# A change to a kernel

A Trainium2 kernel in raw Bass. Each change is traced through the code before it is run; then its result is given, and at the end why.

## The inputs

From the reference program:

~~~python
D_MODEL = 2048
BATCH = 1
SEQ = 256
DEPTH = 2
DEC_BATCH = 8
DEC_SEQ = 8
PAST_LEN = 2048
PAGE_SIZE = 128
MIX_WIDTH = D_MODEL
SB_HEAD_DIM = 64
SB_WIDTH = MIX_WIDTH // 4
SB_HEADS = SB_WIDTH // SB_HEAD_DIM
SB_BLOCK = 128
SB_BIAS_NEAR = -4.0
SB_BIAS_FAR = -10.0
SSD_HEAD_DIM = 64
SSD_WIDTH = MIX_WIDTH // 2
SSD_HEADS = SSD_WIDTH // SSD_HEAD_DIM
SSD_GROUPS = 2
SSD_STATE = 128
SSD_CONV = 4
SSD_CHUNK = 128
SSD_CONV_DIM = SSD_WIDTH + 2 * SSD_GROUPS * SSD_STATE
POOL_WIDTH = MIX_WIDTH - SB_WIDTH - SSD_WIDTH
POOL_WINDOWS = (2, 4, 8, 16)
POOL_GROUPS = len(POOL_WINDOWS)
POOL_GROUP_DIM = POOL_WIDTH // POOL_GROUPS
POOL_HIST = max(POOL_WINDOWS) - 1
D_FF = ((8 * D_MODEL // 3 + 255) // 256) * 256
FFN_CONV = 3
RMS_EPS = 1e-6
SPLITS = (SB_WIDTH, 2 * SB_WIDTH, 3 * SB_WIDTH,
          3 * SB_WIDTH + SSD_WIDTH,
          3 * SB_WIDTH + SSD_WIDTH + SSD_CONV_DIM,
          3 * SB_WIDTH + SSD_WIDTH + SSD_CONV_DIM + SSD_HEADS)
~~~

The reference program's inputs, by name, type and shape:

~~~text
x_prompt: float32 [1, 256, 2048]
x_sample: float32 [8, 8, 2048]
cache_k: float32 [2, 160, 128, 8, 64]
cache_v: float32 [2, 160, 128, 8, 64]
page_table: int32 [8, 16]
state_ssm: float32 [2, 8, 16, 64, 128]
state_ssm_conv: float32 [2, 8, 3, 1536]
state_pool: float32 [2, 8, 15, 512]
state_ffn_conv: float32 [2, 8, 2, 5632]
norm1: float32 [2, 2048]
w_in: float32 [2, 2048, 4624]
sb_bias: float32 [2, 8]
ssd_conv_w: float32 [2, 4, 1536]
ssd_conv_b: float32 [2, 1536]
dt_bias: float32 [2, 16]
a_log: float32 [2, 16]
d_skip: float32 [2, 16]
ssd_norm: float32 [2, 1024]
pool_w: float32 [2, 4, 128, 128]
pool_scale: float32 [2, 512]
w_out: float32 [2, 2048, 2048]
norm2: float32 [2, 2048]
w_gate: float32 [2, 2048, 5632]
w_up: float32 [2, 2048, 5632]
ffn_conv_w: float32 [2, 3, 5632]
ffn_conv_b: float32 [2, 5632]
w_down: float32 [2, 5632, 2048]
final_norm: float32 [2048]
~~~

## The kernel

This version passes the check below. Parts that the changes do not touch are left out, as marked.

~~~python
import concourse.bass as bass
from concourse import mybir
from collections import namedtuple
from contextlib import ExitStack
F32 = mybir.dt.float32
F32R = mybir.dt.float32r
I32 = mybir.dt.int32
ALU = mybir.AluOpType
ACT = mybir.ActivationFunctionType
AX = mybir.AxisListType
ds = bass.ds
P = 128
D = 2048
DEPTH = 2
SEQ = 256
NB = 8
NT = 8
# ... lines 18 to 20 left out
SAMP = NB * NT
TOK = SEQ + SAMP
KT = D // P
SBW = 512
SBH = 8
SBT = SBW // P
# ... lines 27 to 56 left out
PAIRS = NB // 2
CHUNKS = 4 * PAIRS
CPAGES = 4
RING = 8
# ... lines 61 to 64 left out
MIX = {0: ("b", 0), 1: ("x", 0, 0), 2: ("x", 0, 1), 3: ("cum", 0), 4: ("dec",), 5: ("ctail", 0),
# ... lines 66 to 80 left out
SLOT = {step: slot for slot, step in MIX.items()}
# ... lines 82 to 87 left out
K_ID, K_GE, K_LE, K_ONE, K_NEG, K_SLE, K_SONE, K_SNEG, K_CNT, K_SEQ, K_HEAD, K_TOK, NCON = (
# ... lines 89 to 91 left out
def build(nc, a, o):
    with ExitStack() as ctx:
# ... lines 94 to 105 left out
        def sem(name):
            return ctx.enter_context(nc.semaphore(name))
        x = sb("x", [P, KT, TOK])
        hh_at = at[0]
        hh = sb("hh", [P, KT, TOK], F32R)
        hl_at = at[0]
        hl = sb("hl", [P, KT, TOK], F32R)
# ... lines 113 to 123 left out
        neg_m = sb("neg_m", [P, PAIRS * SAMP])
# ... lines 125 to 132 left out
        hb = sb("hb", [P, 1])
# ... lines 134 to 156 left out
        sn = sb_at("sn", [P, PAIRS * SAMP], F32, wdt_at + 2048)
# ... lines 158 to 161 left out
        qp = sb_at("qp", [P, PAIRS, 2, SBT, 32], F32, raw_at + 20480)
# ... lines 163 to 185 left out
        def layer_views(l):
# ... lines 187 to 189 left out
            hi, lo = ((hh, hl), (ah, al))[l % 2]
            qkv = at_("qkv", [P, 3 * SBT, TOK], r2)
            return Views(
                hh=hi, hl=lo, qkv=qkv, q=qkv[:, 0:SBT, :], k=qkv[:, SBT:2 * SBT, :], v=qkv[:, 2 * SBT:3 * SBT, :],
# ... lines 194 to 200 left out
                k_tok=at_("k_tok", [P, 3, SBW], r1 + 5120),
                rn=at_("rn", [P, PAIRS * SAMP], r2),
                an=at_("an", [P, PAIRS * SAMP], r2 + 1024),
                kT=[at_("kT0", [P, SBT, 512], r1 + 25600), kT1],
                wz=at_("wz", [P, 2, CPAGES, SBT, 32], r1 + 33792),
                lq=at_("lq", [P, 512], r1 + 37888),
                zn=at_("zn", [P, PAIRS * SAMP], r1 + 39936),
# ... lines 208 to 218 left out
                csS=at_("csS", [P, SSH, SAMP], r2 + 10240),
                cbm=at_("cbm", [P, NG, P], r2 + 14336),
                bm=at_("bm", [SAMP, 2, NG * NS], r2),
# ... lines 222 to 234 left out
        ps = [ctx.enter_context(nc.psum_tensor(f"ps{i}", [P, 512], F32)) for i in range(8)]
        ident = con[:, K_ID:K_ID + P]
# ... lines 237 to 239 left out
        at_stage = {n: sem(f"{n}_at_stage") for n in ("pe", "act", "dve", "pool")}
        raw_loaded = [sem(f"raw_loaded{i}") for i in range(4)]
        hi_done, lo_done, unit_done, group_out = sem("hi_done"), sem("lo_done"), sem("unit_done"), sem("group_out")
        conv_done, silu_done, part_ready = sem("conv_done"), sem("silu_done"), sem("part_ready")
        con_loaded = sem("con_loaded")
        pages_loaded, first_loaded, first_T, first_out = (sem("pages_loaded"), sem("first_loaded"), sem("first_T"),
                                                          sem("first_out"))
        last_T, last_out, last_stored, root_taken = sem("last_T"), sem("last_out"), sem("last_stored"), sem("root_taken")
        par_loaded, rows_loaded, rows_T, par_out = sem("par_loaded"), sem("rows_loaded"), sem("rows_T"), sem("par_out")
        frow_loaded, frow_T = sem("frow_loaded"), sem("frow_T")
# ... lines 250 to 255 stand in the diff
            sem("z_mm"), sem("z_out"), sem("z_log"), sem("z_sp"), sem("s_mm"), sem("z_arg"), sem("z_w"))
        o_mm, o_out, o_hi = sem("o_mm"), sem("o_out"), sem("o_hi")
        qk_ready, v_ready = sem("qk_ready"), sem("v_ready")
        k_loaded = [sem(f"k_loaded{i}") for i in range(RING)]
        v_loaded, v_used = [sem(f"v_loaded{i}") for i in range(RING)], sem("v_used")
        k_T = sem("k_T")
        kT_out = {"act": sem("kT_out_act"), "dve": sem("kT_out_dve")}
        n_mm, n_in, n_log, n_arg, n_w, n_T, n_out = (sem("n_mm"), sem("n_in"), sem("n_log"), sem("n_arg"), sem("n_w"),
                                                     sem("n_T"), sem("n_out"))
        q_mm, q_abs, q_log, q_arg, q_w, w_T, w_out = (sem("q_mm"), sem("q_abs"), sem("q_log"), sem("q_arg"), sem("q_w"),
                                                      sem("w_T"), sem("w_out"))
        p_masked, p_fold, p_high, p_low = sem("p_masked"), sem("p_fold"), sem("p_high"), sem("p_low")
        dt_abs, dt_log, cend_sum, cend_exp = sem("dt_abs"), sem("dt_log"), sem("cend_sum"), sem("cend_exp")
        sel_loaded, poolw_loaded = sem("sel_loaded"), sem("poolw_loaded")
        mix_mm, mix_read = [sem(f"mix_mm{i}") for i in range(2)], [sem(f"mix_read{i}") for i in range(2)]
        blk_exp, blk_xw, c_min, c_exp, c_w = sem("blk_exp"), sem("blk_xw"), sem("c_min"), sem("c_exp"), sem("c_w")
        ptail_in, p_diff, p_hi = sem("ptail_in"), sem("p_diff"), sem("p_hi")
        y_sq, y_sq_s, y_ms, y_root, y_normed, y_high = (
            sem("y_sq"), sem("y_sq_s"), sem("y_ms"), sem("y_root"), sem("y_normed"), sem("y_high"))
        s_loaded, s_stored = [sem(f"s_loaded{i}") for i in range(4)], [sem(f"s_stored{i}") for i in range(4)]
        s_decayed, s_bm, snew_stored = sem("s_decayed"), sem("s_bm"), sem("snew_stored")
        tail_stored, ftail_T, ftail_out = sem("tail_stored"), sem("ftail_T"), sem("ftail_out")
        passed = sem("passed")
# ... lines 279 to 313 left out
        def tokens(blk):
            return (blk * P, P) if blk < 2 else (SEQ, SAMP)
# ... lines 316 to 318 left out
        def _(sync):
# ... lines 320 to 332 left out
            for l in range(DEPTH):
# ... lines 334 to 350 left out
                for q in range(CHUNKS):
                    for k in range(RING):
                        slot = RING * (q - 1) + k
                        if q == 0:
                            sync.wait_ge(lo_done, (l * BODIES + B_XP + 1) * 8 + 2 * (k // 4) + 2)
                        else:
                            sync.wait_ge(k_T, l * (CHUNKS * 8) + (slot + 1))
# ... lines 358 to 395 left out
        def _(pool):
# ... lines 397 to 429 left out
            for l in range(DEPTH):
# ... lines 431 to 434 left out
                pool.wait_ge(k_tok_out, l * 3 + 3)
                pool.wait_ge(v_tok_out, l * 3 + 3)
                for name, src in (("k", k_tok), ("v", v_tok)):
                    pool.dma_start(o[f"new_{name}_prompt"][l, 0].rearrange("(c p) h d -> p c (h d)", p=P),
                                   src[:, 0:2, :]).then_inc(kv_stored, 16)
                    pool.dma_start(o[f"new_{name}_sample"][l].rearrange("b t h d -> (b t) (h d)"),
                                   src[0:SAMP, 2, :]).then_inc(kv_stored, 16)
# ... lines 442 to 449 left out
                def pooled(g):
# ... lines 451 to 467 left out
                    pool.tensor_tensor(news, news, xps[:, g, :, PH:], ALU.subtract).then_inc(p_diff, 1)
# ... lines 469 to 490 left out
                def gate(blk):
# ... lines 492 to 498 left out
                    pool.tensor_tensor(z[:, 0:4, cols], z[:, 0:4, cols], z[:, 4:8, cols], ALU.add).then_inc(y_sq, 1)
# ... lines 500 to 520 left out
                pool.wait_ge(kv_stored, l * 64 + 64)
                for qn in range(CHUNKS + 3):
                    for k in range(8):
                        slot = 8 * qn + k
# ... lines 525 to 583 left out
            pool.dma_start(o["y_sample"].rearrange("b t d -> (b t) d"), xout[0:SAMP, 2, :]).then_inc(last_stored, 16)
            pool.wait_ge(last_stored, 32)
        @block.scalar
        def _(act):
# ... lines 588 to 631 left out
            def log1p_exp(ap):
                act.activation(ap, ap, ACT.Exp, scale=-1.0)
                act.drain()
                return act.activation(ap, ap, ACT.Ln, bias=1.0)
# ... lines 636 to 639 left out
            for t in range(KT):
                plane_high(views[0].hh[:, t, :], t, C_N1)
            for l in range(DEPTH):
                (hh, hl, sb_qkv, q, k, v, z, v_tok, hbuf, za, prow, plrow, crow, k_tok, rn, an, kT, wz, lq, zn, rz, wq, o_rows,
# ... lines 644 to 652 left out
                def head_logs(n):
                    act.wait_ge(z_out, l * 8 + n + 1)
                    act.activation(za[:, n % 2, :], hbuf[:, n % 4, :], ACT.Abs)
                    act.drain()
                    log1p_exp(za[:, n % 2, :]).then_inc(z_log, 1)
                def head_weights(n):
                    act.wait_ge(z_arg, l * 8 + n + 1)
                    act.activation(hbuf[:, n % 4, :], hbuf[:, n % 4, :], ACT.Exp).then_inc(z_w, 1)
                def heads(u):
                    if u == 7:
                        act.wait_ge(dt_abs, l + 1)
                        act.activation(dtb[:, 1:2], dtb[:, 1:2], ACT.Exp)
                        log1p_exp(dtT[:, 1, :]).then_inc(dt_log, 1)
                    if u == 11:
                        act.wait_ge(cend_sum, l + 1)
                        act.activation(cend[:], cend[:], ACT.Exp).then_inc(cend_exp, 1)
# ... lines 669 to 672 left out
                left = side_bodies(l, B_QKV, 3, (None, lambda: norm_root(l * 2 + 1)), None, heads, 2 if l else 0)
                left = side_bodies(l, B_XBC, 3, left, silu_xbc, heads)
                left = side_bodies(l, B_Z, 2, left, silu_z, heads)
                left = side_bodies(l, B_XP, 1, left, None, heads)
# ... lines 677 to 688 stand in the diff
                                   ).then_inc(n_out, 1)
                def key_copy(q, k):
                    act.wait_ge(k_T, l * (CHUNKS * 8) + (8 * q + k + 1))
                    if q and k % 4 == 0:
                        act.wait_ge(q_mm, l * GROUPS + (2 * q + k // 4 - 1))
                    act.activation(kT[k // 4][:, :, P * (k % 4):P * (k % 4) + P],
                                   ps[4][:].rearrange("p (j s) -> p j s", j=SBT), ACT.Copy).then_inc(kT_out["act"], 1)
                def chunk_logs(q):
# ... lines 697 to 699 left out
                    act.activation(lq[:], ps[q % 2][:], ACT.Abs, bias=hb[:]).then_inc(q_abs, 1)
                    act.drain()
                    log1p_exp(lq[:]).then_inc(q_log, 1)
                def chunk_weights(q):
                    act.wait_ge(q_arg, l * CHUNKS + (q + 1))
                    act.activation(wq[:], wq[:], ACT.Exp).then_inc(q_w, 1)
                def weights_out(q):
# ... lines 707 to 712 stand in the diff
                                            ACT.Copy)
                    mm.then_inc(w_out, 1)
                def pair_high(pi):
                    act.wait_ge(p_fold, l * PAIRS + pi + 1)
                    act.activation(hh[:, 0:SBT, SEQ + 16 * pi:SEQ + 16 * pi + 16],
                                   ps[2][:, 0:64].rearrange("p (j t) -> p j t", j=SBT), ACT.Copy).then_inc(p_high, 1)
                def step(s):
# ... lines 720 to 730 left out
                    elif kind == "pool":
                        written(act, l, *MIX[s])
                        act.activation(hh[:, SBT + SST + at[0], :], bank[:, 0:TOK], ACT.Copy,
                                       scale=par[:, C_PS + at[0]:C_PS + at[0] + 1]).then_inc(p_hi, 1)
                    elif kind == "T":
# ... lines 736 to 740 left out
                def exponentials(blk, j):
# ... lines 742 to 744 left out
                    for i in range(4):
                        mm = act.activation(seg[n % 4][0:T, i, 0:T], seg[n % 4][0:T, i, 0:T], ACT.Exp,
                                            bias=tk[0:T, 2, 4 * j + i:4 * j + i + 1])
                    mm.then_inc(c_exp, 1)
                    if blk:
                        dst = cs[j][:] if blk == 1 else csS[:, 4 * j:4 * j + 4, :]
                        act.activation(dst, bank[:, 0:4 * T].rearrange("p (h t) -> p h t", h=4), ACT.Exp
                                       ).then_inc(mix_read[b], 1)
                def blk_ends(blk):
                    T = tokens(blk)[1]
                    read(act, l, "cum", blk)
                    act.activation(tk[0:T, 3, :], tk[0:T, 3, :], ACT.Exp).then_inc(blk_exp, 1)
                def norm_y(s):
                    if s == SLOT["sum", 1] + 1:
                        act.wait_ge(y_ms, l + 1)
                        act.activation(rstd[:], rstd[:], ACT.Sqrt).then_inc(y_root, 1)
                    t = s - (SLOT["sum", 1] + 4)
                    if 0 <= t < SST:
                        act.wait_ge(y_normed, l * SST + t + 1)
                        act.activation(y_hi[:, t, :], y[:, t, :], ACT.Copy).then_inc(y_high, 1)
                for qn in range(CHUNKS + 3):
# ... lines 766 to 772 stand in the diff
                        if k == 6 and 1 <= qn <= CHUNKS:
                            chunk_weights(qn - 1)
                        step(8 * qn + k)
                        if MIX.get(8 * qn + k - 1, ("",))[0] == "c":
                            exponentials(*MIX[8 * qn + k - 1][1:])
                        for blk in range(3):
                            if 8 * qn + k == SLOT["cum", blk] + 1:
# ... lines 780 to 809 left out
                def next_planes(i, g):
# ... lines 811 to 814 left out
                    for t in (4 * i + 2 * g, 4 * i + 2 * g + 1):
                        plane_high(views[l + 1].hh[:, t, :], t, C_N1)
# ... lines 817 to 825 left out
        def _(pe):
            def products(l, base, n, planes, half=8, between=None, ready=None, side=None, swap=0):
                hi, lo = planes
                def one(b, between=None, ready=None):
                    g0 = (l * BODIES + b)
                    for s in range(4):
# ... lines 832 to 835 left out
                        for h in range(2):
                            pe.wait_ge(lo_done, g0 * 8 + (2 * s + h + 9))
                            for kk in range(h * half // 2, (h + 1) * half // 2):
                                if ready and s < 2:
                                    ready((s % 2) * half + kk)
                                for t in range(2):
                                    row = (s % 2 ^ swap) * half + kk
                                    out = ps[2 * (s // 2) + t][:, 0:TOK]
                                    w = slice(t * P, t * P + P)
# ... lines 845 to 884 left out
            pe.transpose(ps[7][:, 0:KT], frows[:], ident[0:KT, 0:KT]).then_inc(first_T, 1)
# ... lines 886 to 896 left out
            for l in range(DEPTH):
# ... lines 898 to 907 left out
                def histories():
# ... lines 909 to 913 left out
                    for t in range(PLT):
                        mm = pe.transpose(ps[6][:, t * 120:t * 120 + 120], plrow[:, t * P:(t + 1) * P],
                                          ident[0:120, 0:120])
                    mm.then_inc(rows_T, 1)
                def dt_product():
                    pe.wait_ge(wdt_ready, l + 1)
                    for t in range(KT):
                        pe.matmul(ps[4][0:SSH, 0:TOK], wdt_hi[:, t, :], hh[:, t, :], start=(t == 0), stop=False)
                        pe.matmul(ps[4][0:SSH, 0:TOK], wdt_hi[:, t, :], hl[:, t, :], start=False, stop=False)
                        mm = pe.matmul(ps[4][0:SSH, 0:TOK], wdt_lo[:, t, :], hh[:, t, :], start=False,
# ... lines 924 to 933 left out
                def head_z(n):
# ... lines 935 to 937 left out
                    r, b = slice(DH * (n % 2), DH * (n % 2) + DH), ps[4 + n % 2]
# ... lines 939 to 951 left out
                def values_T(c):
                    T = P if c < 2 else SAMP
# ... lines 954 to 959 left out
                    for t in range(SBT):
                        mm = pe.transpose(ps[7][0:T, t * P:(t + 1) * P], v[:, t, c * P:c * P + T], ident)
                    mm.then_inc(v_tok_T, 1)
                def head_out(n):
# ... lines 964 to 968 left out
                    r, b = slice(DH * (n % 2), DH * (n % 2) + DH), ps[7]
# ... lines 970 to 983 left out
                products(l, B_QKV, 3, h_planes, between=first_between, ready=in_ready, side=heads)
                products(l, B_XBC, 3, h_planes, side=heads)
                products(l, B_Z, 2, h_planes, side=heads)
                products(l, B_XP, 1, h_planes, side=heads)
# ... lines 988 to 1005 stand in the diff
                        mm = pe.transpose(ps[6][0:SAMP, P * pi:P * pi + P], zn[:, SAMP * pi:SAMP * pi + SAMP], ident)
                    mm.then_inc(n_T, 1)
                def key_page(q, k):
                    n = 8 * q + k
# ... lines 1010 to 1012 left out
                    for j in range(SBT):
                        mm = pe.transpose(ps[4 + n % 2][:, j * P:(j + 1) * P], kring[:, k, j * P:(j + 1) * P], ident)
                    mm.then_inc(k_T, 1)
                def chunk_z(q, bb):
                    for eng in ("act", "dve"):
# ... lines 1018 to 1029 stand in the diff
                        pe.wait_ge(p_low, l * PAIRS + (q - 1) // 4)
                    for p in range(CPAGES):
                        mm = pe.transpose(ps[2][:, p * P:(p + 1) * P], wq[:, p * P:(p + 1) * P], ident)
                    mm.then_inc(w_T, 1)
                def value_page(q, k):
# ... lines 1035 to 1038 left out
                    if first:
                        if q:
                            pe.wait_ge(p_masked, l * PAIRS + q // 4)
                        else:
                            pe.wait_ge(n_out, l + 1)
                        for j in range(SBT):
                            pe.matmul(ps[6][32 * j:32 * j + 32, 0:P], wnT[:, q // 4, 32 * j:32 * j + 32],
                                      v_tok[0:SAMP, 2, j * P:(j + 1) * P], start=True, stop=False)
                    for j in range(SBT):
                        mm = pe.matmul(ps[6][32 * j:32 * j + 32, 0:P], wz[:, k // 4, k % 4, j, :],
                                       vring[:, k, j * P:(j + 1) * P], start=False, stop=last)
                    mm.then_inc(v_used, 1)
                def pair_fold(pi):
                    pe.wait_ge(p_masked, l * PAIRS + (pi + 1))
# ... lines 1053 to 1059 stand in the diff
                    kind, *at = MIX[s]
                    b, n = USE[MIX[s]]
                    bank = ps[MIX_BANKS[b]]
                    if n:
                        pe.wait_ge(mix_read[b], l * USES[b] + n)
                    if kind in ("b", "x", "cum", "c", "y"):
                        blk = at[0]
                        t0, T = tokens(blk)
                        cols = slice(t0, t0 + T)
                        le = tri_le if blk < 2 else con[0:T, K_SLE:K_SLE + T]
                        one = ones if blk < 2 else con[0:T, K_SONE:K_SONE + T]
                    if kind == "b":
                        for t in range(NG):
                            pe.transpose(bank[0:T, t * P:(t + 1) * P], xc[:, SST + t, cols], ident)
                        for i in range(2):
                            mm = pe.transpose(bank[0:T, 256 + i * SSH:256 + (i + 1) * SSH], dtT[:, i, cols],
                                              ident[0:SSH, 0:SSH])
                    elif kind == "x":
                        for t in range(4):
                            mm = pe.transpose(bank[0:T, t * P:(t + 1) * P], xc[:, 4 * at[1] + t, cols], ident)
                    elif kind == "cum":
# ... lines 1081 to 1086 left out
                    elif kind == "c":
# ... lines 1088 to 1091 left out
                    elif kind == "y":
# ... lines 1093 to 1104 left out
                    elif kind == "s":
# ... lines 1106 to 1116 left out
                    elif kind == "n":
# ... lines 1118 to 1123 left out
                    elif kind == "ctail":
                        for t in range(4):
                            mm = pe.transpose(bank[0:27, t * P:(t + 1) * P], tail_c[:, 4 * at[0] + t, :], ident)
                    elif kind == "ptail":
                        pe.wait_ge(ptail_in, l + 1)
                        for t in range(PLT):
                            if at[0] == 0:
                                mm = pe.transpose(bank[0:PH, t * P:(t + 1) * P], xp[:, t, SEQ:SEQ + PH], ident)
                            else:
                                mm = pe.transpose(bank[0:NB * PH, t * P:(t + 1) * P], ptmp[:, t, :], ident)
                    elif kind == "dec":
# ... lines 1135 to 1137 left out
                    elif kind == "pool":
# ... lines 1139 to 1142 left out
                    elif kind == "T":
                        i, h = at
                        pe.wait_ge(s_loaded[i % 4], l * 32 + 16 * (i // 4 + 1))
                        for j in range(4):
                            mm = pe.transpose(bank[:, j * P:(j + 1) * P], s_seq[i % 4][:, 4 * h + j, :], ident)
                    elif kind == "Y":
# ... lines 1149 to 1155 left out
                    elif kind == "N":
# ... lines 1157 to 1161 left out
                        for j in range(4):
                            mm = pe.matmul(bank[:, j * NS:(j + 1) * NS], xw[0:SAMP, (4 * h + j) * P:(4 * h + j + 1) * P],
                                           bm[:, i % 2, h * NS:(h + 1) * NS], start=True, stop=True)
                    elif kind == "sum":
                        cols = slice(0, SEQ) if at[0] == 0 else slice(SEQ, TOK)
# ... lines 1167 to 1173 left out
                for qn in range(CHUNKS + 3):
                    for slot in range(8):
                        if qn < CHUNKS:
                            key_page(qn, slot)
                        if 2 <= qn < CHUNKS + 2:
# ... lines 1179 to 1185 stand in the diff
                        if slot == 5 and qn < CHUNKS:
                            chunk_z(qn, 0)
                        step(8 * qn + slot)
                    if 1 <= qn <= CHUNKS:
                        weights_T(qn - 1)
                meet(pe, "pe", stage(l, M_MIX))
                def gate_history():
                    pe.wait_ge(frow_loaded, (l + 1) * 64)
                    for t in range(FT):
                        r = slice(32 * (t // 11), 32 * (t // 11) + 16)
                        mm = pe.transpose(ps[4 + t // 11][:, (t % 11) * 16:(t % 11 + 1) * 16],
                                          frow[r, (t % 11) * P:(t % 11 + 1) * P], ident[r, r])
# ... lines 1198 to 1214 left out
            for n in range(12):
                c, j = n // 4, n % 4
                T = P if c < 2 else SAMP
                if n >= 4:
                    pe.wait_ge(last_out, n - 3)
                for i in range(4):
                    mm = pe.transpose(ps[j][0:T, i * P:(i + 1) * P], x[:, 4 * j + i, c * P:c * P + T], ident)
                mm.then_inc(last_T, 1)
        @block.vector
        def _(dve):
            def lo(l, body, s, rows=8):
                for h in range(2):
                    dve.wait_ge(hi_done, (l * BODIES + body) * 8 + (2 * s + h + 1))
                    half = slice(h * rows // 2, (h + 1) * rows // 2)
                    dve.tensor_tensor(wl[:, s % 2, half, :], raw[:, s, half, :], wh[:, s % 2, half, :].bitcast(F32),
                                      ALU.subtract).then_inc(lo_done, 1)
# ... lines 1231 to 1280 left out
            def plane_low(n, high, low, t, col):
                dve.wait_ge(h_hi, (n - 1) * KT + (t + 1))
                dve.scalar_tensor_tensor(low, x[:, t, :], par[:, col + t:col + t + 1], high.bitcast(F32),
                                         ALU.mult, ALU.subtract).then_inc(h_lo, 1)
# ... lines 1285 to 1288 left out
            def wdt_low(l):
                dve.wait_ge(wdt_split, l + 1)
                dve.tensor_tensor(wdt_lo[:], wdt_raw[:], wdt_hi[:].bitcast(F32), ALU.subtract).then_inc(wdt_ready, 1)
# ... lines 1292 to 1303 left out
            def norm_scale(n):
                dve.wait_ge(sq_sum, n)
                dve.tensor_scalar(rstd[:], ps[7][:, 0:TOK], 1.0 / D, EPS, ALU.mult, ALU.add).then_inc(mean_sq, 1)
# ... lines 1307 to 1386 left out
            for l in range(DEPTH):
# ... lines 1388 to 1436 left out
                def head_in(n):
                    dve.wait_ge(z_mm, l * 8 + n + 1)
                    dve.scalar_tensor_tensor(hbuf[:, n % 4, :], ps[4 + n % 2][:, 0:384], hbias[:, n:n + 1],
                                             con[:, K_NEG:K_NEG + 384], ALU.add, ALU.add).then_inc(z_out, 1)
                def head_softplus(n):
# ... lines 1442 to 1444 left out
                    dve.scalar_tensor_tensor(sp[:, n % 2, :], hbuf[:, n % 4, :], 0.0, za[:, n % 2, :], ALU.max, ALU.add
                                             ).then_inc(z_sp, 1)
                def head_argument(n):
                    dve.wait_ge(s_mm, l * 8 + n + 1)
                    dve.tensor_tensor(hbuf[:, n % 4, :], hbuf[:, n % 4, :], ps[6][:, 0:384], ALU.subtract
                                      ).then_inc(z_arg, 1)
                def head_take(n):
                    r = slice(DH * (n % 2), DH * (n % 2) + DH)
                    dve.wait_ge(o_mm, l * 8 + n + 1)
                    dve.tensor_copy(q[r, n // 2, 0:SEQ], ps[7][r, 0:SEQ]).then_inc(o_out, 1)
                def value_rows(c):
                    T = P if c < 2 else SAMP
                    dve.wait_ge(v_tok_T, l * 3 + c + 1)
                    dve.tensor_copy(v_tok[0:T, c, :], ps[7][0:T, :]).then_inc(v_tok_out, 1)
                def heads(u):
                    if u == 5:
                        dve.tensor_scalar(dtT[:, 0, :], dtT[:, 0, :], dtb[:, 0:1], None, ALU.add)
# ... lines 1462 to 1464 left out
                    if u == 9:
                        dve.wait_ge(dt_log, l + 1)
                        dve.scalar_tensor_tensor(dtT[:, 0, :], dtT[:, 0, :], 0.0, dtT[:, 1, :], ALU.max, ALU.add)
# ... lines 1468 to 1470 left out
                        dve.tensor_reduce(cend[:, 0:2], dtT[:, 1, 0:SEQ].rearrange("p (c t) -> p c t", c=2), AX.X, ALU.add)
                        dve.tensor_reduce(cend[:, 2:10], dtT[:, 1, SEQ:TOK].rearrange("p (c t) -> p c t", c=NB), AX.X,
                                          ALU.add).then_inc(cend_sum, 1)
# ... lines 1474 to 1485 left out
                left = bodies(l, B_XBC, 3, left, take_xbc, side=heads)
                left = bodies(l, B_Z, 2, left, take_z, side=heads)
                left = bodies(l, B_XP, 1, left, take_xp, side=heads)
                left()
# ... lines 1490 to 1496 stand in the diff
                    for bb in range(2):
                        for pi in range(PAIRS):
                            t0 = SEQ + (2 * pi + bb) * NT
                            mm = dve.tensor_copy(qp[r, pi, bb, :, 16 * bb + 8 * e:16 * bb + 8 * e + 8],
                                                 q[r, :, t0:t0 + NT])
                mm.then_inc(q_ready, 1)
# ... lines 1503 to 1523 stand in the diff
                        dve.wait_ge(q_mm, l * GROUPS + (2 * q + k // 4 - 1))
                    dve.tensor_copy(kT[k // 4][:, :, P * (k % 4):P * (k % 4) + P],
                                    ps[5][:].rearrange("p (j s) -> p j s", j=SBT)).then_inc(kT_out["dve"], 1)
                def chunk_relu(q):
                    dve.wait_ge(q_abs, l * CHUNKS + (q + 1))
                    dve.tensor_scalar(rz[:], ps[q % 2][:], hb[:], 0.0, ALU.add, ALU.max)
                    dve.drain()
                def chunk_argument(q):
                    before = sq2[(q - 1) % 2][:, 0:1] if q % 4 else sn[:, SAMP * (q // 4):SAMP * (q // 4) + 1]
                    dve.wait_ge(q_log, l * CHUNKS + (q + 1))
                    dve.tensor_tensor_scan(sq2[q % 2][:, ::-1], rz[:, ::-1], lq[:, ::-1], before, ALU.add, ALU.add)
# ... lines 1535 to 1537 left out
                    dve.scalar_tensor_tensor(wq[:], ps[q % 2][:], hb[:], sq2[q % 2][:], ALU.add, ALU.subtract
                                             ).then_inc(q_arg, 1)
                def pair_mask(pi):
                    dve.wait_ge(v_used, l * (CHUNKS * 8) + 32 * (pi + 1))
                    if pi:
                        dve.wait_ge(p_fold, l * PAIRS + pi)
# ... lines 1544 to 1547 left out
                def pair_low(pi):
                    dve.wait_ge(p_high, l * PAIRS + pi + 1)
                    cols = slice(SEQ + 16 * pi, SEQ + 16 * pi + 16)
                    dve.tensor_tensor(hl[:, 0:SBT, cols], ps[2][:, 0:64].rearrange("p (j t) -> p j t", j=SBT),
                                      hh[:, 0:SBT, cols].bitcast(F32), ALU.subtract).then_inc(p_low, 1)
                def step(s):
# ... lines 1554 to 1560 left out
                    if kind in ("b", "x", "cum", "y", "c"):
                        blk = at[0]
                        t0, T = tokens(blk)
                        cols = slice(t0, t0 + T)
# ... lines 1565 to 1573 left out
                    elif kind == "b":
# ... lines 1575 to 1578 left out
                    elif kind == "x":
# ... lines 1580 to 1584 left out
                    elif kind == "cum":
# ... lines 1586 to 1588 left out
                        dve.tensor_tensor(tk[0:T, 3, :], bank[0:T, 16:32], tk[0:T, 2, :], ALU.add)
# ... lines 1590 to 1592 left out
                    elif kind == "y":
# ... lines 1594 to 1599 left out
                    elif kind == "n":
                        h = at[0]
                        for j in range(4 * h, 4 * h + 4):
                            mm = dve.scalar_tensor_tensor(snew[:, j, :], snat[:, j, :], dec[:, j, 1:2],
                                                          bank[:, (j % 4) * NS:(j % 4 + 1) * NS], ALU.mult, ALU.add)
                        mm.then_inc(mix_read[b], 1)
                    elif kind == "ctail":
                        dve.tensor_copy(ctail[:, 512 * at[0]:512 * at[0] + 512], bank[0:27, :]).then_inc(mix_read[b], 1)
                    elif kind == "ptail":
                        rows = (PH, NB * PH)[at[0]]
                        dve.tensor_copy((ptailP, ptail)[at[0]][0:rows, :], bank[0:rows, :]).then_inc(mix_read[b], 1)
                    elif kind == "dec":
                        dve.tensor_copy(dec[:], bank[:, 0:80].rearrange("p (j c) -> p j c", j=SST)
                                        ).then_inc(mix_read[b], 1)
                    elif kind == "pool":
                        g = at[0]
                        dve.wait_ge(p_hi, l * PLT + g + 1)
                        dve.scalar_tensor_tensor(pool_lo[:, g, :], bank[:, 0:TOK], par[:, C_PS + g:C_PS + g + 1],
                                                 hh[:, SBT + SST + g, :].bitcast(F32), ALU.mult, ALU.subtract
                                                 ).then_inc(mix_read[b], 1)
                    elif kind == "Y":
                        i = at[0]
                        v5 = bank[:, 0:128].rearrange("p (j e t) -> p j e t", j=SST, e=2)
                        for e in range(2):
                            r = slice(DH * e, DH * e + DH)
                            dst = y[r, :, SEQ + i * NT:SEQ + (i + 1) * NT]
                            mm = dve.tensor_tensor(dst, dst, v5[r, :, e, :], ALU.add)
                        mm.then_inc(mix_read[b], 1)
                    elif kind == "N":
# ... lines 1629 to 1632 left out
                        dve.tensor_tensor(dst, dst, bank[:].rearrange("p (j n) -> p j n", j=4), ALU.add
                                          ).then_inc(mix_read[b], 1)
                    elif kind == "sum":
                        cols = slice(0, SEQ) if at[0] == 0 else slice(SEQ, TOK)
                        mm = dve.tensor_scalar(rstd[:, cols], bank[:, cols], 1.0 / SSW, EPS, ALU.mult, ALU.add)
# ... lines 1638 to 1653 left out
                def norm_y(s):
                    cols = slice(SEQ, TOK)
                    if s == SLOT["Y", NB - 1] + 1:
# ... lines 1657 to 1660 left out
                        dve.tensor_tensor(z[:, 0:4, cols], z[:, 0:4, cols], z[:, 4:8, cols], ALU.add).then_inc(y_sq_s, 1)
                    if s == SLOT["sum", 1] + 2:
# ... lines 1663 to 1665 left out
                    t = s - (SLOT["sum", 1] + 3)
                    if 0 <= t < SST:
                        dve.scalar_tensor_tensor(y[:, t, :], y[:, t, :], par[:, C_SN + t:C_SN + t + 1], rstd[:],
                                                 ALU.mult, ALU.mult).then_inc(y_normed, 1)
                    t = s - (SLOT["sum", 1] + 5)
# ... lines 1671 to 1682 stand in the diff
                            chunk_argument(qn - 1)
                        if k == 6 and qn >= 6 and qn % 4 == 2:
                            pair_low((qn - 6) // 4)
                        if k == 7 and qn >= 5 and qn % 4 == 1:
                            pair_mask((qn - 5) // 4)
                        if slot - 3 in MIX and MIX[slot - 3][0] == "c":
                            head_weights(*MIX[slot - 3][1:])
                        step(slot)
                        norm_y(slot)
# ... lines 1692 to 1709 left out
                for part, tiles in enumerate(PARTS):
                    up, down = B_PART[part]
                    def take_gate_up(i, g, banks, t0=t0, done=done):
# ... lines 1713 to 1723 left out
                        else:
# ... lines 1725 to 1732 left out
                            dve.tensor_copy(hh[:, ds(i * 2, 2), :], gc[:])
                            dve.drain()
                            dve.tensor_tensor(hl[:, ds(i * 2, 2), :], gc[:], hh[:, ds(i * 2, 2), :].bitcast(F32),
                                              ALU.subtract)
# ... lines 1737 to 1830 left out
~~~

## The check

Each version is built for the chip and then run in the instruction-level simulator with its race detector on. The run must end, and the outputs must be finite and agree with the reference within bounds. A version can fail by a data race, a semaphore race, a deadlock, NaN or inf, wrong values, a read of memory that it has not written, or a refusal by the build. The simulator fills memory that was never written with NaN and refuses most reads of bytes that still belong to an earlier tile.

## Change 1, to the kernel above

~~~diff
--- before.py
+++ after.py
@@ -250,6 +250,7 @@
         h_hi, h_lo, squares, sq_sum, mean_sq, root = (sem("h_hi"), sem("h_lo"), sem("squares"), sem("sq_sum"),
                                                       sem("mean_sq"), sem("root"))
         wdt_split, wdt_ready, dt_mm, dt_rows = sem("wdt_split"), sem("wdt_ready"), sem("dt_mm"), sem("dt_rows")
+        wz_zero = sem("wz_zero")
         k_tok_T, k_tok_out, v_tok_T, v_tok_out = sem("k_tok_T"), sem("k_tok_out"), sem("v_tok_T"), sem("v_tok_out")
         kv_stored, q_ready = sem("kv_stored"), sem("q_ready")
         z_mm, z_out, z_log, z_sp, s_mm, z_arg, z_w = (
@@ -677,12 +678,14 @@
                 meet(act, "act", stage(l, M_IN))
                 act.wait_ge(o_out, l * 8 + 8)
                 act.activation(hh[:, 0:SBT, 0:SEQ], q[:, :, 0:SEQ], ACT.Copy).then_inc(o_hi, 1)
-                act.wait_ge(n_in, l + 1)
-                act.activation(an[:], zn[:], ACT.Abs)
-                act.drain()
-                log1p_exp(an[:]).then_inc(n_log, 1)
-                act.wait_ge(n_arg, l + 1)
-                act.activation(zn[:], zn[:], ACT.Exp).then_inc(n_w, 1)
+                def new_logs():
+                    act.wait_ge(n_in, l + 1)
+                    act.activation(an[:], zn[:], ACT.Abs)
+                    act.drain()
+                    log1p_exp(an[:]).then_inc(n_log, 1)
+                def new_weights():
+                    act.wait_ge(n_arg, l + 1)
+                    act.activation(zn[:], zn[:], ACT.Exp).then_inc(n_w, 1)
                 def new_keys_out():
                     act.wait_ge(n_T, l + 1)
                     act.activation(wnT[:].rearrange("k a r -> k (a r)"), ps[6][0:SAMP, :], ACT.Copy
@@ -707,6 +710,8 @@
                     act.wait_ge(w_T, l * CHUNKS + (q + 1))
                     if q:
                         act.wait_ge(v_used, l * (CHUNKS * 8) + 8 * q)
+                    else:
+                        act.wait_ge(wz_zero, l + 1)
                     for bb in range(2):
                         mm = act.activation(wz[:, bb, :, :, 16 * bb:16 * bb + 16].rearrange("p a j c -> p (a j) c"),
                                             ps[2][:].rearrange("p (a c) -> p a c", c=32)[:, :, 16 * bb:16 * bb + 16],
@@ -766,7 +771,11 @@
                     for k in range(8):
                         if qn < CHUNKS and k % 2 == 0:
                             key_copy(qn, k)
-                        if k == 4 and qn == 0:
+                        if qn == 0 and k == 2:
+                            new_logs()
+                        if qn == 0 and k == 5:
+                            new_weights()
+                        if qn == 1 and k == 0:
                             new_keys_out()
                         if k == 4 and qn >= 6 and qn % 4 == 2:
                             pair_high((qn - 6) // 4)
@@ -988,18 +997,17 @@
                 meet(pe, "pe", stage(l, M_IN))
                 for c in range(3):
                     T = P if c < 2 else SAMP
-                    if c == 2:
-                        pe.wait_ge(k_tok_out, l * 3 + 1)
                     for t in range(SBT):
-                        mm = pe.transpose(ps[4 + c % 2][0:T, t * P:(t + 1) * P], k[:, t, c * P:c * P + T], ident)
+                        mm = pe.transpose(ps[c][0:T, t * P:(t + 1) * P], k[:, t, c * P:c * P + T], ident)
                     mm.then_inc(k_tok_T, 1)
-                pe.wait_ge(q_ready, l + 1)
-                for pi in range(PAIRS):
-                    for bb in range(2):
-                        for j in range(SBT):
-                            mm = pe.matmul(ps[6][32 * j:32 * j + 32, SAMP * pi:SAMP * pi + SAMP], qp[:, pi, bb, j, :],
-                                           k[:, j, SEQ:TOK], start=(bb == 0), stop=(bb == 1))
-                mm.then_inc(n_mm, 1)
+                def new_scores():
+                    pe.wait_ge(q_ready, l + 1)
+                    for pi in range(PAIRS):
+                        for bb in range(2):
+                            for j in range(SBT):
+                                mm = pe.matmul(ps[6][32 * j:32 * j + 32, SAMP * pi:SAMP * pi + SAMP], qp[:, pi, bb, j, :],
+                                               k[:, j, SEQ:TOK], start=(bb == 0), stop=(bb == 1))
+                    mm.then_inc(n_mm, 1)
                 def new_keys():
                     pe.wait_ge(n_w, l + 1)
                     for pi in range(PAIRS):
@@ -1018,12 +1026,16 @@
                         pe.wait_ge(kT_out[eng], l * (CHUNKS * 4) + (4 * q + 2 * bb + 2))
                     if bb == 0 and q >= 2:
                         pe.wait_ge(q_arg, l * CHUNKS + (q - 1))
+                    elif bb == 0:
+                        pe.wait_ge(k_tok_out, l * 3 + q + 1)
                     for j in range(SBT):
                         mm = pe.matmul(ps[q % 2][32 * j:32 * j + 32, :], qp[:, q // 4, bb, j, :], kT[bb][:, j, :],
                                        start=(bb == 0), stop=(bb == 1))
                     mm.then_inc(q_mm, 1)
                 def weights_T(q):
                     pe.wait_ge(q_w, l * CHUNKS + (q + 1))
+                    if q == 0:
+                        pe.wait_ge(k_tok_out, l * 3 + 3)
                     if q:
                         pe.wait_ge(w_out, l * CHUNKS + q)
                     if q >= 5 and q % 4 == 1:
@@ -1053,7 +1065,6 @@
                     pe.wait_ge(w_out, l * CHUNKS + min(4 * pi + 5, CHUNKS))
                     pe.matmul(ps[2][:, 0:64], o_rows[:], tok_m[:].rearrange("p j b t -> p (j b t)"), start=True, stop=True
                               ).then_inc(p_fold, 1)
-                pe.wait_ge(k_tok_out, l * 3 + 3)
                 def step(s):
                     if s not in MIX:
                         return
@@ -1179,7 +1190,9 @@
                             value_page(qn - 2, slot)
                         if slot == 1 and 1 <= qn <= CHUNKS:
                             chunk_z(qn - 1, 1)
-                        if slot == 3 and qn == 0:
+                        if slot == 1 and qn == 0:
+                            new_scores()
+                        if slot == 7 and qn == 0:
                             new_keys()
                         if slot == 3 and qn >= 6 and qn % 4 == 2:
                             pair_fold((qn - 6) // 4)
@@ -1490,7 +1503,6 @@
                 value_rows(2)
                 meet(dve, "dve", stage(l, M_IN))
                 dve.memset(qp[:], 0.0)
-                dve.memset(wz[:], 0.0)
                 dve.drain()
                 for e in range(2):
                     r = slice(DH * e, DH * e + DH)
@@ -1503,21 +1515,23 @@
                 for c in range(3):
                     T = P if c < 2 else SAMP
                     dve.wait_ge(k_tok_T, l * 3 + c + 1)
-                    dve.tensor_copy(k_tok[0:T, c, :], ps[4 + c % 2][0:T, :]).then_inc(k_tok_out, 1)
-                dve.wait_ge(o_hi, l + 1)
-                dve.tensor_tensor(hl[:, 0:SBT, 0:SEQ], q[:, :, 0:SEQ], hh[:, 0:SBT, 0:SEQ].bitcast(F32), ALU.subtract)
-                dve.wait_ge(n_mm, l + 1)
-                dve.scalar_tensor_tensor(zn[:], ps[6][:, 0:PAIRS * SAMP], hb[:], neg_m[:],
-                                         ALU.add, ALU.add).then_inc(n_in, 1)
-                dve.drain()
-                dve.tensor_scalar(rn[:], zn[:], 0.0, None, ALU.max)
-                dve.drain()
-                dve.wait_ge(n_log, l + 1)
-                for pi in range(PAIRS):
-                    c = slice(SAMP * pi, SAMP * pi + SAMP)
-                    dve.tensor_tensor_scan(sn[:, c][:, ::-1], rn[:, c][:, ::-1], an[:, c][:, ::-1], 0.0, ALU.add, ALU.add)
-                dve.drain()
-                dve.tensor_tensor(zn[:], zn[:], sn[:], ALU.subtract).then_inc(n_arg, 1)
+                    dve.tensor_copy(k_tok[0:T, c, :], ps[c][0:T, :]).then_inc(k_tok_out, 1)
+                def prompt_low():
+                    dve.wait_ge(o_hi, l + 1)
+                    dve.tensor_tensor(hl[:, 0:SBT, 0:SEQ], q[:, :, 0:SEQ], hh[:, 0:SBT, 0:SEQ].bitcast(F32), ALU.subtract)
+                def new_arguments():
+                    dve.wait_ge(n_mm, l + 1)
+                    dve.scalar_tensor_tensor(zn[:], ps[6][:, 0:PAIRS * SAMP], hb[:], neg_m[:],
+                                             ALU.add, ALU.add).then_inc(n_in, 1)
+                    dve.drain()
+                    dve.tensor_scalar(rn[:], zn[:], 0.0, None, ALU.max)
+                def new_sums():
+                    dve.wait_ge(n_log, l + 1)
+                    for pi in range(PAIRS):
+                        c = slice(SAMP * pi, SAMP * pi + SAMP)
+                        dve.tensor_tensor_scan(sn[:, c][:, ::-1], rn[:, c][:, ::-1], an[:, c][:, ::-1], 0.0, ALU.add, ALU.add)
+                    dve.drain()
+                    dve.tensor_tensor(zn[:], zn[:], sn[:], ALU.subtract).then_inc(n_arg, 1)
                 def key_copy(q, k):
                     dve.wait_ge(k_T, l * (CHUNKS * 8) + (8 * q + k + 1))
                     if q and k % 4 == 1:
@@ -1671,12 +1685,22 @@
                     if 0 <= t < SST:
                         dve.wait_ge(y_high, l * SST + t + 1)
                         dve.tensor_tensor(y_lo[:, t, :], y[:, t, :], y_hi[:, t, :].bitcast(F32), ALU.subtract)
-                dve.wait_ge(kv_stored, l * 64 + 64)
                 for qn in range(CHUNKS + 3):
                     for k in range(8):
                         slot = 8 * qn + k
                         if qn < CHUNKS and k % 2:
                             key_copy(qn, k)
+                        if slot == 0:
+                            prompt_low()
+                        if slot == 1:
+                            new_arguments()
+                        if slot == 4:
+                            new_sums()
+                        if slot == 5:
+                            dve.memset(wz[:], 0.0)
+                            dve.drain().then_inc(wz_zero, 1)
+                        if slot == SLOT["y", 0, 0]:
+                            dve.wait_ge(kv_stored, l * 64 + 64)
                         if k == 3 and 1 <= qn <= CHUNKS:
                             chunk_relu(qn - 1)
                         if k == 5 and 1 <= qn <= CHUNKS:
~~~

### Trace

1. Hunks in order.
 - Semaphore `wz_zero` is added.
 - ACT: the `an`/`zn` work becomes `new_logs` and `new_weights`. `weights_out(0)` waits `wz_zero`. The calls sit at qn 0, k 2 and k 5, and `new_keys_out` moves from qn 0, k 4 to qn 1, k 0.
 - PE: the `k` transposes move from ps[4], ps[5], ps[4] to ps[0], ps[1], ps[2]. The scores become `new_scores` at slot 1, and `new_keys` moves from slot 3 to slot 7. `chunk_z` waits `k_tok_out` for q 0 and 1, and `weights_T(0)` waits for it at 3. The wait on 3 before `step` goes.
 - DVE: the `wz` memset moves to slot 5. `prompt_low`, `new_arguments` and `new_sums` go to slots 0, 1 and 4. A drain after `rn` disappears. The `kv_stored` wait moves to `SLOT["y", 0, 0]`.

2. Banks of the `k` transposes. PE writes ps[0..2] after `meet(pe, "pe", stage(l, M_IN))`. The body products used `ps[2 * (s // 2) + t]`, that is 0..3, and DVE drains them before its own meet. The interior of `meet` is left out; the old code also reused banks 4 and 5 right behind it. DVE reads `ps[c][0:T, :]` after `k_tok_T` reaches l*3+c+1, and c 0, 1, 2 raise `k_tok_out` to 1, 2, 3 (4, 5, 6 in layer 1).
 Next writers: `chunk_z(0, 0)` writes ps[0] at slot 5 after `k_tok_out` >= l*3+1. `chunk_z(1, 0)` writes ps[1] after l*3+2. `chunk_z(2, 0)` takes the `q_arg` branch. `weights_T(0)` writes ps[2] after l*3+3. The bb 1 call follows bb 0 on PE. All three banks are covered.

3. Does `key_page(0, 0)` need the removed wait? It writes ps[4], which no longer receives `k_tok`. Its other old users are the head products before M_IN. Closed.

4. Bank 6. `new_scores` writes it, and DVE reads it before `n_in`. ACT's `new_logs` waits `n_in`, DVE's `new_sums` waits `n_log`, ACT's `new_weights` waits `n_arg`, and `new_keys` waits `n_w` before transposing into bank 6. `new_keys_out` waits `n_T`. The first value page is at qn 2 and waits `n_out` before its matmuls. Each reuse is ordered by the chain.

5. Deadlock, qn 0.
 - PE: page 0, step 0, page 1, `new_scores` (needs `q_ready`, raised by DVE before its loop). Pages 2..6 need `kT_out` from two pages earlier, the lines being left out.
 - DVE: slot 0 `prompt_low` needs `o_hi`, which ACT raises before its loop. Slot 1 copies page 1, then needs `n_mm`.
 - ACT: k 0 copies page 0; k 2 copies page 2, then needs `n_in` from DVE slot 1.
 - DVE slot 4 needs `n_log` from ACT k 2. ACT k 5 needs `n_arg` from DVE slot 4. PE slot 7 needs `n_w` from ACT k 5.
 - Mixing steps: PE's step 6 needs an older bank read at about slot 4, and DVE's slot 4 needs ACT k 2 and PE's step 4, which comes before step 6, so PE's slot 7 closes no ring. `chunk_z(0, 0)` at slot 5 needs pages 0..3.
 - qn 1: ACT `key_copy(1, 0)` needs `k_T` 9, issued by PE after `new_keys`, which needs only ACT k 5. It also needs `q_mm` 1, from slot 5. Then `new_keys_out` finds `n_T` posted.
 Every wait points backward. Layer 1 adds l multiples only, and each semaphore has one raise per layer in each role. No cycle.

6. `wz`. DVE: `dve.memset(wz[:], 0.0)` then `dve.drain().then_inc(wz_zero, 1)`. A drain's increment comes after the engine is idle. ACT `weights_out(0)` waits l+1. PE reads `wz` only for value pages at qn 2 and later, behind `w_out`. DVE slot 5 depends on nothing in `weights_out`. In layer 1 the zeroing follows the M_IN meet, hence the last layer 0 value page. Bytes r1+33792..37888 touch neither `kT0` (ends 33792) nor `lq` (starts 37888). Closed.

7. Lifetimes in the qkv region. `qkv` is 12*320*4 = 15360 bytes at r2: q 0..5120, k 5120..10240, v 10240..15360. `rn` is r2..1024 and `an` 1024..2048, both over q.
 `rn` is written at DVE slot 1, after `prompt_low` at slot 0 read q. `an` is written by ACT after `n_in`, raised after `prompt_low` on the same engine, and ACT's own read of q for `hh` came earlier. `qp` copies of q also precede.
 k is now read by PE at slot 1, after DVE's step(0) may run. Printed views over it: `bm` is r2..2048, `csS` starts at 10240, `cbm` at 14336. The gap 2048..10240 is 8192 bytes, the size of four `cs` tiles of 2048, which `exponentials` writes for blk 1 only; their address is left out. Blk 1 comes well after `("b", 0)`, the x steps and `cum` of block 0. `bm` against the longer life of `rn` and `an`: it serves the per-sample "N" steps, which follow block 2. No printed overlap early on.

8. The missing drain on `rn`. `new_arguments` ends with `dve.tensor_scalar(rn[:], zn[:], 0.0, None, ALU.max)`, and `new_sums` scans `rn` after `n_log`. `n_log` descends from `n_in`, raised before `rn` is written, so it does not order this pair. The Trainium skill (VectorE page) warns that the pipeline flush alone does not make a same-engine read-after-write safe; a semaphore or one intervening DVE op removes the stale read. Here steps 1 and 2, `key_copy(0, 3)` and step 3 intervene, several instructions. For the race detector a wait or an explicit drain is wanted: step 3 is `("cum", 0)`, whose line `dve.tensor_tensor(tk[0:T, 3, :], bank[0:T, 16:32], tk[0:T, 2, :], ALU.add)` reads `tk[.., 2, ..]`. Lines 1586 to 1588 before it are left out; a drain there would cover `rn`. This stays an open risk. `zn` itself is drained in `new_arguments`, and `sn` is drained before the subtraction.

9. `kv_stored` moved. The DMA reads `k_tok`, r1+5120..11264, and `v_tok`. The rows `v_tok[0:SAMP, 2, :]` are needed by value pages through the last pair, so nothing in the loop may overwrite them before that. For `k_tok`, DVE writes before the first y slot come from "b", "x", "cum", "ctail", "dec" and "c" steps. Their addresses are mostly left out, so an overlap of `k_tok` with `seg` or a tail tile cannot be tested. The wait is placed before `step(slot)` of the first y, which fits `y` as the tenant. DVE's issue at that slot holds nothing Pool's stores need, since Pool stores after `k_tok_out` 3 and `v_tok_out` 3.

10. `kT` written earlier. ACT now copies page 0 before `n_w`. `kT0` is r1+25600..33792, apart from `zn` at 39936 and `k_tok`. Page 4 is the first into `kT1`, after `new_scores` at PE slot 1. `hl` gets `prompt_low` at slot 0, far before `pair_low`, in other columns.

11. Legality: no new operand form appears. `ps[2][0:64, ...]` takes fp32 transposes as before, and only one more semaphore is taken.

12. Weighing: no printed line shows a fault. The riskiest new accesses are the scan of `rn` without its own drain and the early DVE writes against `k_tok`. The bank reuse, the riskiest one fully visible, is closed by `pe.wait_ge(k_tok_out, l * 3 + q + 1)` and, for ps[2], `pe.wait_ge(k_tok_out, l * 3 + 3)`. A pass is forecast, with a data race as the alternative.

Verdict before the run: it passes the check (chance of passing: 77 in 100).

### Result

The version passed the check. It also gave the right result on a Trainium2 chip.

## Why change 1 passed

A near version failed with a data race:

~~~text
RaceCondition: Single-core race (core 0)
WRITE(rn_0_124) without proper synchronization with prior op READ(qkv_0_114) which is Activation instruction #147, but this WRITE is only synchronized with Activation instructions through #146.
Prior Instruction I-10295 : ACT Activation wait:S[o_out]>=8 out=[dt.float32r@hh_50_set:[[5120, 128], [320, 4], [1, 256]]] in=[dt.float32@qkv_0_114_set:[[3840, 128], [320, 4], [1, 256]], 0, 1, 0] func=ActivationFunctionType.Copy  update:S[o_hi]++1
[cut]
~~~

From that version to this one:

~~~diff
--- before.py
+++ after.py
@@ -1691,8 +1691,8 @@
                         if qn < CHUNKS and k % 2:
                             key_copy(qn, k)
+                        if slot == 0:
+                            prompt_low()
                         if slot == 1:
                             new_arguments()
-                        if slot == 2:
-                            prompt_low()
                         if slot == 4:
                             new_sums()
~~~

The tightest place is the storage that `q` shares with `rn`: both views start at `r2`. ACT reads `q` for `hh` and raises `o_hi`. DVE later writes `rn` in `new_arguments`, whose own wait is only `n_mm`; the printed `n_mm` chain runs through PE and does not carry ACT's read of `q`. What orders the write is `dve.wait_ge(o_hi, l + 1)` in `prompt_low`, called at slot 0, before `new_arguments` at slot 1 on the same engine. `prompt_low` also holds DVE's last read of `q`.

The near version called `prompt_low` at slot 2, after `new_arguments`. Its message names exactly that pair: WRITE(rn_0_124) against READ(qkv_0_114) by the ACT Copy that updates `S[o_hi]++1`, with DVE synchronized only through ACT #146, one short of #147. Moving the call to slot 0 puts the wait for #147 first.

`an` lies over `q` too, but ACT itself reads `q` first and writes `an` only after `n_in`, which DVE raises after `prompt_low`. The deciding rule, that a write over aliased bytes needs a wait reaching the other engine's read, comes from the message and the code.

The trace in hindsight. The forecast was right. Step 7 decided it: `rn` is written "after `prompt_low` at slot 0 read q". It cites ACT's read as "earlier" without quoting the `o_hi` wait, which is the closing line. Step 12 ranks other places as riskiest and misses this one.

Step 6's "DVE slot 5 depends on nothing in `weights_out`" is true within one layer, which is what rules out a ring. Read across layers it is too broad: step 6 itself puts layer 1 behind the M_IN meet and layer 0's pages, which do need layer 0's `weights_out`.

Three smaller statements are false as written. Step 3 names only the head products as other old users of ps[4], but `dt_product` writes it too. Step 5 says that each semaphore has one raise per layer in each role, but `k_tok_out` has three, as step 2 counts. Step 9 lists only mixing steps as DVE's writes before the first y slot, but `key_copy`, `new_arguments` and `new_sums` also write there.

The simulator pass settles the doubts on `rn`'s missing drain (step 8) and on `k_tok` (step 9) for the checker; the chip run shows only a right result. Steps 2, 5, 7, 8 and 9 rested partly on left-out lines.

To carry over. When straight-line work is split into functions called at different slots, check for each write over aliased bytes that the wait covering the other engine's last read of them still comes earlier on the writing engine.
